# A change to a kernel

A Trainium2 kernel in Tile for eight cores. Each change is traced through the code before it is run; then its result is given, and at the end why.

## The inputs

From the reference program:

~~~python
D_MODEL = 2048
BATCH = 1
SEQ = 512
DEPTH = 2
HEAD_DIM = 128
H_FOX = 6
H_DSA = 6
H_MEM = 4
D_FOX = H_FOX * HEAD_DIM
D_DSA = H_DSA * HEAD_DIM
D_MEMG = H_MEM * HEAD_DIM
D_MIX = D_FOX + D_DSA + D_MEMG
IDX_HEADS = 16
IDX_DIM = 64
INDEX_TOPK = 256
N_MEM = 256
Q_BLOCK = 128
ROPE_THETA = 10000.0
LN_EPS = 1e-5
ALPHA = (2 * DEPTH) ** 0.25
BETA = (8 * DEPTH) ** -0.25
NEG = -1e30
SPLITS = (
    D_FOX, D_FOX, D_FOX, D_FOX, H_FOX,
    D_DSA, D_DSA, D_DSA, D_DSA,
    IDX_HEADS * IDX_DIM, IDX_DIM, IDX_HEADS,
    D_MEMG, D_MEMG,
)
N_IN = sum(SPLITS)
kernel_name = "hybrid_fox_dsa_memory_deepnorm"
_drawn_inputs = setup_float32
def setup_float32(seed: int = 0) -> dict:
    key = jax.random.key(0)
    ks = jax.random.split(key, 8)
    x = jax.random.normal(ks[0], (BATCH, SEQ, D_MODEL), jnp.float32)
    mem = jax.random.normal(ks[1], (BATCH, N_MEM, D_MODEL), jnp.float32)
    w_in = jax.random.normal(ks[2], (DEPTH, D_MODEL, N_IN), jnp.float32) * D_MODEL ** -0.5
    b_forget = 3.0 + 0.5 * jax.random.normal(ks[3], (DEPTH, H_FOX), jnp.float32)
    w_mem_kv = jax.random.normal(ks[4], (DEPTH, D_MODEL, 2 * D_MEMG), jnp.float32) * D_MODEL ** -0.5
    w_out = jax.random.normal(ks[5], (DEPTH, D_MIX, D_MODEL), jnp.float32) * (D_MIX ** -0.5) * BETA
    ln_gain = 1.0 + 0.05 * jax.random.normal(ks[6], (DEPTH, D_MODEL), jnp.float32)
    ln_bias = 0.02 * jax.random.normal(ks[7], (DEPTH, D_MODEL), jnp.float32)
    return {"x": x, "mem": mem, "w_in": w_in, "b_forget": b_forget, "w_mem_kv": w_mem_kv,
            "w_out": w_out, "ln_gain": ln_gain, "ln_bias": ln_bias}
def setup_float32(seed=0):
    import zlib
    import numpy as np
    out = dict(_drawn_inputs(seed))
    spreads = {}
    factors = {'mem': 3.724, 'b_forget': 22.944, 'w_mem_kv': 3.653}
    for name, (base, spread) in spreads.items():
        noise = np.random.default_rng([zlib.crc32(name.encode()), seed]).standard_normal(out[name].shape)
        drawn = base * np.exp(spread * noise) if base else spread * noise
        out[name] = __import__('jax').numpy.asarray(drawn.astype(out[name].dtype))
    for name, factor in factors.items():
        out[name] = (out[name] * factor).astype(out[name].dtype)
    return out
def setup_inputs():
    return {k: jnp.asarray(v).astype(jnp.bfloat16) for k, v in setup_float32(0).items()}
~~~

## The kernel

This version passes the check below.

~~~python
import numpy as np
import ml_dtypes
import concourse.bass as bass
import concourse.tile as tile
from concourse import mybir
BF = mybir.dt.bfloat16
F32 = mybir.dt.float32
ALU = mybir.AluOpType
ACTF = mybir.ActivationFunctionType
AX = mybir.AxisListType
G8 = [list(range(8))]
NEG = -1e30
ALPHA = float((2 * 2) ** 0.25)
EPS = 1e-5
QSCALE = float(128 ** -0.5)
NK = (256, 256, 384, 512)
def input_shard_spec():
    return {}
def _tables():
    def tab(half):
        inv = (np.float32(10000.0) ** (-np.arange(half, dtype=np.float32) / np.float32(half))).astype(np.float32)
        ang = np.arange(512, dtype=np.float32)[:, None] * inv[None, :]
        c, s = np.cos(ang).T, np.sin(ang).T
        return np.concatenate([c, c], 0), np.concatenate([s, s], 0)
    c128, s128 = tab(64)
    c64, s64 = tab(32)
    c64, s64 = np.concatenate([c64, c64], 0), np.concatenate([s64, s64], 0)
    sgn = np.where(np.arange(128) < 64, -1.0, 1.0)[:, None]
    pos = np.arange(512)
    caus = np.where(pos[:, None] >= pos[None, :], 0.0, NEG).astype(np.float32)
    per = np.zeros((8, 128, 3584), np.float32)
    own = np.zeros((8, 128, 130), np.float32)
    for r in range(8):
        dsa = 3 <= r < 6
        per[r, :, 256:768] = c128 if dsa else 1.0
        per[r, :, 768:1280] = s128 * sgn if dsa else 0.0
        m = np.zeros((128, 4, 512), np.float32)
        if r < 6:
            m[:] = caus.reshape(4, 128, 512).transpose(1, 0, 2)
        else:
            m[:, :, 256:] = NEG
        if r < 3:
            for t in range(2):
                for part in range(3):
                    per[r, 32 * part + 2 * r + t, 1280 + t * 128:1280 + t * 128 + 128] = -1.0
        per[r, :, 1536:] = m.reshape(128, 4, 2, 256).transpose(0, 2, 1, 3).reshape(128, 2048)
        rows = (128 * np.arange(4)[:, None] + 16 * r + np.arange(16)[None, :]).reshape(-1)
        for kh in range(2):
            per[r, 64 * kh:64 * kh + 64, 0:256] = caus[rows, 256 * kh:256 * kh + 256]
        own[r, :, 0:64], own[r, :, 64:128] = c64[:, rows], s64[:, rows]
        own[r, :, 128], own[r, :, 129] = not dsa, QSCALE * (not dsa)
    bf = ml_dtypes.bfloat16
    return per.reshape(1024, -1).astype(bf), own.reshape(1024, 130)
def _consts():
    r64 = np.zeros((128, 128), np.float32)
    for b in (0, 64):
        for m in range(32):
            r64[b + m + 32, b + m] = -1.0
            r64[b + m, b + m + 32] = 1.0
    e = np.tile(np.eye(64, dtype=np.float32), (2, 1))
    i1 = np.eye(128, dtype=np.float32)
    hi = np.float32(ml_dtypes.bfloat16(1.0 / QSCALE))
    return np.concatenate([i1, r64, -i1, -hi * i1, -(np.float32(1.0 / QSCALE) - hi) * i1, e], 1).astype(ml_dtypes.bfloat16)
def kernel(tc, ins, outs):
    nc = tc.nc
    x, mem, w_in = ins["x"], ins["mem"], ins["w_in"]
    b_f, w_mem, w_out = ins["b_forget"], ins["w_mem_kv"], ins["w_out"]
    ln_g, ln_b = ins["ln_gain"], ins["ln_bias"]
    out = outs[0]
    per_np, own_np = _tables()
    cst_d = nc.inline_tensor(_consts(), name="cst")
    per_d = nc.inline_tensor(per_np, name="per")
    otab_d = nc.inline_tensor(own_np, name="otab")
    pid = nc.sync.partition_id()
    col_off = nc.sync.snap(256 * pid)
    iq_off = nc.sync.snap(6150 + 128 * pid)
    pid128 = nc.sync.snap(128 * pid)
    ge3 = (pid + 5) // 8
    ge6 = (pid + 2) // 8
    q_off = nc.sync.snap(256 * pid + 2310 * ge3 + 3408 * ge6)
    g_off = nc.sync.snap(2304 + 256 * pid + 2310 * ge3 + 1616 * ge6)
    k_off = nc.sync.snap(768 + 256 * pid + 2310 * ge3)
    m_off = nc.sync.snap(256 * (pid % 2))
    pid32 = nc.sync.snap(32 * pid)
    pe_pid = nc.tensor.partition_id()
    dv_row = nc.vector.snap(16 * nc.vector.partition_id())
    pe_m = nc.tensor.snap(((pe_pid // 3 + 1) % 2) * 2048)
    pe_x = nc.tensor.snap(((pe_pid + 2) // 8) * 4096)
    with (
        tc.sbuf_pool(name="cst", bufs=1) as cp,
        tc.sbuf_pool(name="wts", bufs=1) as wp,
        tc.sbuf_pool(name="act", bufs=1) as ap,
        tc.sbuf_pool(name="wk2", bufs=2) as wk,
        tc.sbuf_pool(name="wk3", bufs=5) as wk3,
        tc.psum_pool(name="pmm", bufs=3) as pmm,
        tc.psum_pool(name="pss", bufs=2) as pss,
        tc.psum_pool(name="ppt", bufs=2) as ppt,
        tc.psum_pool(name="pms", bufs=1) as pms,
    ):
        dma = nc.sync.dma_start
        def put(cc, dsts, srcs, pat="R p f -> S p R f", sizes=None):
            sems = [T["free"].pop(0) for _ in dsts] if cc is T.get("cc") else cc.sems
            inc = [cc.remote_dma_broadcast_einops(d, s, remote_sem=q, repeat=pat, sizes=sizes) for q, d, s in zip(sems, dsts, srcs)]
            for q, n, d in zip(sems, inc, dsts):
                cc.wait_inc(q, n, acquire=[d])
        def gather(dsts, srcs, pat="R p f -> S p R f", sizes=None):
            with tc.collective(replica_groups=G8, shared_outs=list(dsts), sems=len(dsts)) as cc:
                put(cc, dsts, srcs, pat, sizes)
        def alltoall(dst, src):
            with tc.collective(replica_groups=G8, shared_outs=[dst[:]], sems=1) as cc:
                (rs,) = cc.sems
                inc = cc.remote_dma_broadcast_einops(dst[:], src[:], remote_sem=rs, rearrange="R p S f -> S p R f")
                cc.wait_inc(rs, inc, acquire=[dst[:]])
        def gated(ins_, on):
            if on is not None:
                tc.add_manual_dep(ins_.ins, on.ins.name, mybir.DependencyInfo(mybir.DependencyClass.Sync, mybir.DependencyReason.DATA), reason="dma order")
        vw = lambda a: a.rearrange("(t p) n -> p t n", p=128)
        def load(W, nm, l, on=None):
            wi = w_in[l]
            if nm == "sm":
                t = W[nm] = wp.tile([128, 16, 102], BF, name=f"wsm{l}")
                nc.gpsimd.memset(t[:, :, 80:96], 0.0)
                gated(dma(out=t[:, :, 0:80], in_=vw(w_in[l, :, 7174:7254])), on)
                gated(dma(out=t[:, :, 96:102], in_=vw(w_in[l, :, 3072:3078])), on)
            elif nm == "iq":
                t = W[nm] = wp.tile([128, 16, 128], BF, name=f"wiq{l}")
                gated(dma(out=t[:], in_=vw(w_in[l, :, bass.ds(iq_off, 128)])), on)
            elif nm == "o":
                t = W[nm] = wp.tile([128, 16, 256], BF, name="wo")
                gated(dma(out=t[:], in_=vw(w_out[l, :, bass.ds(col_off, 256)])), on)
            elif nm in "qg":
                t = W[nm] = wp.tile([128, 16, 256], BF, name=f"w{nm}{l}")
                gated(dma(out=t[:], in_=vw(w_in[l, :, bass.ds(q_off if nm == "q" else g_off, 256)])), on)
        def load_kv(W, l, on=None, what="kv"):
            for nm in what:
                W[nm] = wp.tile([128, 16, 256], BF, name=f"w{nm}")
            with tc.If(pid < 6) as cmp:
                for nm in what:
                    d = nm == "v"
                    gated(dma(out=W[nm][:], in_=vw(w_in[l, :, bass.ds(k_off + 768 * d, 256)])), on)
            with cmp.Else():
                for nm in what:
                    d = nm == "v"
                    gated(dma(out=W[nm][:], in_=vw(w_mem[l, :, bass.ds(m_off + 512 * d, 256)])), on)
        cst = cp.tile([128, 704], BF, name="cstt")
        dma(out=cst[:, 0:128], in_=cst_d[:, 0:128])
        xr = cp.tile([128, 4, 256], BF, name="xr")
        xv = x[0, :, bass.ds(col_off, 256)].rearrange("(b p) c -> p b c", p=128)
        for hf in range(2):
            dma(out=xr[:, 2 * hf:2 * hf + 2, :], in_=xv[:, 2 * hf:2 * hf + 2, :])
        ident, r64, nident = (cst[:, i * 128:i * 128 + 128] for i in range(3))
        isq, e2 = cst[:, 384:640], cst[:, 640:704]
        WS = [{}, {}]
        bfc = cp.tile([128, 2], BF, name="bfc")
        otab = cp.tile([128, 130], F32, name="otabt")
        lof = otab[:, 128:130]
        mrow = cp.tile([32, 2048], BF, name="mrow")
        pcs = cp.tile([128, 1280], BF, name="pcs")
        cau2, cost, sint = pcs[:, 0:256], pcs[:, 256:768], pcs[:, 768:1280]
        sel = cp.tile([128, 256], BF, name="selt")
        msk = cp.tile([128, 16, 256], BF, name="msk")
        mskF = msk[:].rearrange("p s k -> p (s k)")
        gbc = cp.tile([128, 2, 2], BF, name="gbc")
        gbf = cp.tile([128, 2, 2], F32, name="gbf")
        gbr = cp.tile([128, 2, 256], BF, name="gbr")
        def ln_consts(on):
            for i, src in enumerate((ln_g, ln_b)):
                gated(dma(out=gbc[:, i, :], in_=src[0, bass.ds(col_off, 256)].rearrange("(j p) -> p j", p=128)), on)
                gated(dma(out=gbr[:, i, :], in_=src[1:2, bass.ds(col_off, 256)].to_broadcast([128, 256])), on)
        XM = [cp.tile([128, 2, 16, 256], BF, name=f"XM{hf}") for hf in range(2)]
        XF = [t[:].rearrange("p s t f -> p (s t f)") for t in XM]
        nc.gpsimd.memset(XM[1][:, 1], 0.0)
        bff = cp.tile([128, 2], F32, name="bff")
        mhalf = cp.tile([128, 2], F32, name="mhalf")
        nc.vector.memset(mhalf[:], -0.5)
        qbd = cp.tile([128, 8, 128], BF, name="qbd")
        nc.vector.memset(qbd[:], 0.0)
        csp = cp.tile([128, 512], BF, name="csp")
        nc.vector.memset(csp[:], 0.0)
        smo = cp.tile([128, 64], F32, name="smo")
        nc.vector.memset(smo[:], 0.0)
        T = {}
        ORD = [(j, r) for j in range(2) for r in range(8)]
        fr = slice(64, 70)
        def spread(l, hf, xn):
            pt = [ppt.tile([128, 256], BF, name="xTps", tag="pt") for j in range(2)]
            xo = T["xo", l, hf] = ap.tile([128, 2, 256], BF, name=f"xo{l}{hf}")
            for j in range(2):
                for b in range(2):
                    mm = nc.tensor.transpose(pt[j][:, b * 128:b * 128 + 128], xn[b][:, j * 128:j * 128 + 128], ident)
                if l and j == 0:
                    nc.scalar.activation(out=xo[:, j, :], in_=pt[j][:], func=ACTF.Identity, scale=gbf[:, 0, j:j + 1], bias=gbf[:, 1, j:j + 1])
                elif l:
                    nc.vector.tensor_scalar(out=xo[:, j, :], in0=pt[j][:], scalar1=gbf[:, 0, j:j + 1], scalar2=gbf[:, 1, j:j + 1],
                                            op0=ALU.mult, op1=ALU.add)
                elif j == 0:
                    nc.scalar.copy(xo[:, j, :], pt[j][:])
                else:
                    nc.vector.tensor_copy(xo[:, j, :], pt[j][:])
            return mm
        def send(l, hfs):
            gather([XM[hf][:, 0, j * 8:j * 8 + 8, :] for hf in hfs for j in range(2)], [T["xo", l, hf][:, j, :] for hf in hfs for j in range(2)])
        def mem_T():
            ps = ppt.tile([128, 16, 32], BF, name="mTps", tag="pt")
            for j in range(2):
                for r in range(8):
                    mm = nc.tensor.transpose(ps[:, j * 8 + r, :], mrow[:, (2 * r + j) * 128:(2 * r + j) * 128 + 128], ident[0:32, 0:32])
            mo = ap.tile([128, 16, 32], BF, name="mTo", tag="xo10")
            nc.vector.tensor_copy(mo[:], ps[:])
            return mo, mm
        def mem_send(mo):
            gather([XM[0][:, 1, j * 8:j * 8 + 8, :].rearrange("p t (r f) -> p t r f", f=32) for j in range(2)],
                   [mo[:, j * 8:j * 8 + 8, :] for j in range(2)], "R p t f -> S p t R f")
        def small(l):
            W = WS[l]
            xw = ap.tile([128, 16, 64], BF, name="xw", tag="ft1")
            pk = pss.tile([128, 512], F32, name="pk", tag="s")
            wsm = W["sm"]
            for hf in range(2):
                for j in range(2):
                    nc.vector.tensor_copy(xw[:, j * 8:j * 8 + 8, hf * 32:hf * 32 + 32].rearrange("p t (b q) -> p t b q", b=2),
                                          XM[hf][:, 0, j * 8:j * 8 + 8, :].rearrange("p t (b q) -> p t b q", b=2)[:, :, :, bass.ds(dv_row, 16)])
            for n, (j, r) in enumerate(ORD):
                xs = xw[:, j * 8 + r, :]
                mm = nc.tensor.matmul(pk[0:102, 0:64], wsm[:, 2 * r + j, :], xs, start=n == 0, stop=n == 15, skip_group_check=True)
            ikb = ap.tile([64, 64], BF, name="ikb")
            nc.scalar.copy(ikb[:], pk[0:64, 0:64])
            iwb = ap.tile([128, 64], BF, name="iwb")
            nc.scalar.copy(iwb[64:80, :], pk[64:80, 0:64])
            pk2 = ppt.tile([128, 512], F32, name="pk2", tag="pt")
            nc.tensor.matmul(pk2[0:64, 128:192], r64[0:64, 0:64], ikb[:], start=True, stop=True, skip_group_check=True)
            nc.tensor.matmul(pk2[0:64, 64:80], iwb[64:80, :], ident[64:80, 64:80], start=True, stop=True, skip_group_check=True)
            ika = ap.tile([64, 64], F32, name="ika")
            nc.vector.tensor_tensor(ika[:], pk[0:64, 0:64], otab[0:64, 0:64], op=ALU.mult)
            ikc = ap.tile([64, 64], F32, name="ikc")
            nc.vector.tensor_tensor(ikc[:], pk2[0:64, 128:192], otab[0:64, 64:128], op=ALU.mult)
            nc.vector.tensor_tensor(smo[0:64, :], ika[:], ikc[:], op=ALU.add)
            nc.scalar.copy(smo[fr, :], pk[96:102, 0:64])
            sma = T["sma", l] = ap.tile([128, 8, 64], F32, name="sma")
            gather([sma[:]], [smo[:]])
            wsl = ap.tile([128, 8], F32, name="wsl")
            iwv = pk2[0:64, 64:80].rearrange("p (j t) -> p t j", t=2)
            for t in range(2):
                nc.vector.tensor_copy(wsl[t * 64:t * 64 + 64, :], iwv[:, t])
            wd = T["wd", l] = ap.tile([128, 8, 64], BF, name="wd")
            (nc.gpsimd if l else nc.vector).tensor_tensor(wd[:], e2.unsqueeze(1).to_broadcast([128, 8, 64]), wsl[:].unsqueeze(2).to_broadcast([128, 8, 64]), op=ALU.mult)
        def small_q(l):
            W = WS[l]
            pi = pss.tile([128, 512], F32, name="pi", tag="s")
            for hf in range(2):
                for n, (j, r) in enumerate(ORD):
                    mm = nc.tensor.matmul(pi[:, hf * 256:hf * 256 + 256], W["iq"][:, 2 * r + j, :], XM[hf][:, 0, j * 8 + r, :],
                                          start=hf == 0 and n == 0, stop=n == 15, skip_group_check=True)
            iqs = ap.tile([128, 8, 4, 16], BF, name="iqs")
            nc.scalar.copy(iqs[:], pi[:].rearrange("p (h s f) -> p s h f", h=4, s=8))
            iqr = T["iqr", l] = ap.tile([128, 8, 64], BF, name="iqr")
            alltoall(iqr, iqs[:].rearrange("p s h f -> p s (h f)"))
        def index(l):
            iqr, sma, wd = (T[n, l] for n in ("iqr", "sma", "wd"))
            pri = pss.tile([128, 512], F32, name="prq", tag="s")
            T["pri", l] = nc.tensor.matmul(pri[:], r64, iqr[:].rearrange("p s f -> p (s f)"), start=True, stop=True)
            c_, s_ = (otab[:, o:o + 64].unsqueeze(1).to_broadcast([128, 8, 64]) for o in (0, 64))
            ia = ap.tile([128, 8, 64], F32, name="ia", tag="ft0")
            nc.vector.tensor_tensor(ia[:], iqr[:], c_, op=ALU.mult)
            ic = ap.tile([128, 8, 64], F32, name="ic", tag="ft1")
            nc.vector.tensor_tensor(ic[:], pri[:].rearrange("p (s f) -> p s f", s=8), s_, op=ALU.mult)
            for t in range(2):
                sl = slice(t * 64, t * 64 + 64)
                (nc.gpsimd if l and t else nc.vector).tensor_tensor(qbd[sl, :, sl], ia[sl], ic[sl], op=ALU.add)
            ki = ap.tile([128, 4, 8, 16], BF, name="ki")
            kiv = sma[0:64].rearrange("p r (h f) -> p h r f", h=4)
            nc.vector.tensor_copy(ki[0:64], kiv)
            nc.scalar.copy(ki[64:128], kiv)
            kif = ki[:].rearrange("p h r f -> p (h r f)")
            psc = pms.tile([128, 512], F32, name="psc", tag="ms")
            for j in range(8):
                p = (ppt if j % 2 else pss).tile([128, 512], F32, name="pix", tag="pt" if j % 2 else "s")
                T["px", l, j] = nc.tensor.matmul(p[:], qbd[:, j, :], kif, start=True, stop=True)
                rl = wk.tile([128, 512], BF, name="rl")
                if j % 2 == 0:
                    nc.scalar.activation(out=rl[:], in_=p[:], func=ACTF.Relu)
                else:
                    nc.vector.tensor_scalar(out=rl[:], in0=p[:], scalar1=0.0, scalar2=None, op0=ALU.max)
                for kh in range(2):
                    nc.tensor.matmul(psc[kh * 64:kh * 64 + 64, 0:256], wd[:, j, :], rl[:, kh * 256:kh * 256 + 256],
                                     start=j == 0, stop=j == 7, skip_group_check=True)
            sco = T["sco", l] = ap.tile([128, 256], F32, name="sco")
            nc.vector.tensor_tensor(sco[:], psc[:, 0:256], cau2, op=ALU.add)
        def topk(l):
            sco = T["sco", l]
            srt = ap.tile([128, 128], F32, name="srt")
            wrk = ap.tile([128, 256], F32, name="wrk")
            for it in range(16):
                nc.vector.max(out=srt[:, it * 8:it * 8 + 8], in_=sco[:] if it == 0 else wrk[:])
                if it < 15:
                    mm = nc.vector.match_replace(out=wrk[:], in_to_replace=srt[:, it * 8:it * 8 + 8],
                                                 in_values=sco[:] if it == 0 else wrk[:], imm_value=-3e38)
                if it == 4:
                    T["tk", l] = mm
            oth = ap.tile([64, 128], F32, name="oth")
            nc.vector.tensor_copy(oth[:], srt[64:128, :])
            mx = ap.tile([64, 128], F32, name="mx")
            nc.vector.tensor_tensor(mx[:], srt[0:64, :], oth[:, ::-1], op=ALU.max)
            thr = ap.tile([128, 1], F32, name="thr")
            thm = ap.tile([64, 1], F32, name="thm")
            nc.vector.tensor_reduce(out=thm[:], in_=mx[:], axis=AX.X, op=ALU.min)
            for kh in range(2):
                nc.vector.tensor_scalar(out=thr[kh * 64:kh * 64 + 64, :], in0=thm[:], scalar1=-1e29, scalar2=None, op0=ALU.max)
            T["thr"] = thr
        def decay(l):
            zv = T["sma", l][fr].rearrange("p r (h f) -> p h r f", h=4)
            if l == 0:
                nc.vector.tensor_copy(bff[fr, :], bfc[fr, :])
            v4 = lambda t: t[fr].rearrange("p (h r f) -> p h r f", h=4, r=8)
            lf = wk.tile([128, 512], F32, name="lf", tag="fc")
            gated(nc.vector.tensor_scalar(out=v4(lf), in0=zv, scalar1=bff[fr, l:l + 1], scalar2=0.0, op0=ALU.add, op1=ALU.min), T["px", l, 7])
            za = wk.tile([128, 512], F32, name="za", tag="fa")
            gated(nc.scalar.activation(out=v4(za), in_=zv, func=ACTF.Abs, bias=bff[fr, l:l + 1]), T["px", l, 7])
            nc.scalar.activation(out=za[fr], in_=za[fr], func=ACTF.Exp, scale=-1.0)
            nc.scalar.activation(out=za[fr], in_=za[fr], func=ACTF.Ln, bias=1.0)
            pre = wk.tile([128, 1], F32, name="pre")
            gated(nc.scalar.activation(out=pre[fr, :], in_=za[fr, 0:1], func=ACTF.Exp), T["kli", l])
            cum = wk.tile([128, 512], F32, name="cum", tag="fa")
            gated(nc.vector.tensor_tensor_scan(out=cum[fr], data0=lf[fr], data1=za[fr], initial=0.0, op0=ALU.add, op1=ALU.subtract), T["tk", l])
            gated(nc.scalar.copy(csp[fr, :], cum[fr]), T["kli", l])
            res = wk.tile([128, 512], F32, name="res", tag="fc")
            nc.gpsimd.tensor_tensor(res[fr], cum[fr], csp[fr, :], op=ALU.subtract)
            mdb = ap.tile([128, 512], BF, name="mdb")
            nc.gpsimd.tensor_copy(mdb[fr], res[fr])
            T["dec"] = nc.gpsimd.tensor_tensor(res[fr], res[fr], mdb[fr], op=ALU.subtract)
            gated(nc.scalar.copy(csp[0:6, :], mdb[fr]), T["vc", l])
            gated(nc.scalar.copy(csp[32:38, :], res[fr]), T["vc", l])
        def send_mask(l):
            mb = ap.tile([128, 256], BF, name="mb")
            T["mb", l] = mm = nc.vector.tensor_scalar(out=mb[:], in0=T["sco", l][:], scalar1=T["thr"][:], scalar2=NEG, op0=ALU.is_lt, op1=ALU.mult)
            gated(mm, T["dec"])
            gather([msk[:, 0:8, :]], [mb[:]], "R (g p) k -> S (R p) g k", sizes={"p": 16})
        def proj(l, hf, what):
            W = WS[l]
            X = XM[hf]
            tb = lambda t: t[:, 256 * hf:256 * hf + 256].unsqueeze(1).to_broadcast([128, 2, 256])
            v2 = lambda t: t.rearrange("p (h f) -> p h f", h=2)
            def mms(nm, own):
                p = pmm.tile([128, 512], F32, name=f"p{nm}", tag="mm")
                for h in range(2):
                    for n, (j, r) in enumerate(ORD):
                        c = (j * 8 + r) * 256
                        rhs = X[:, 0, j * 8 + r, :] if own else XF[hf][:, c:c + 4352][:, bass.ds(pe_x, 256)]
                        mm = nc.tensor.matmul(p[:, h * 256:h * 256 + 256], W[nm][:, 2 * r + j, h * 128:h * 128 + 128], rhs,
                                              start=h == 0 and n == 0, stop=n == 15, skip_group_check=True)
                        if h == 0 and n == 8:
                            T["on", l, hf, nm] = mm
                        if nm == "g" and hf and (h, n) == (1 - l, 0):
                            gated(mm, T["mk", l])
                        if l and not hf and (nm, h, n) in (("q", 0, 14), ("g", 0, 0)):
                            gated(mm, T["xt", 1])
                        if not hf and (nm, h, n) == (("g", 0, 10), ("k", 0, 8))[l]:
                            gated(mm, T["px", l, 1])
                        if l and not hf and (nm, h, n) == ("g", 1, 0):
                            gated(mm, T["pri", 1])
                return p, mm
            if what == 'q':
                qT = T["q", l, hf] = ap.tile([128, 2, 512], BF, name=f"qT{hf}")
                p, mm = mms("q", True)
                qb = wk.tile([128, 512], BF, name="qb")
                nc.scalar.mul(qb[:], p[:], QSCALE)
                rb = wk.tile([128, 512], BF, name="rb")
                nc.scalar.copy(rb[0:64], qb[64:128])
                nc.scalar.copy(rb[64:128], qb[0:64])
                qa = wk.tile([128, 512], BF, name="qa", tag="ba")
                eng = nc.gpsimd if hf else nc.vector
                eng.tensor_tensor(v2(qa[:]), v2(qb[:]), tb(cost), op=ALU.mult)
                eng.tensor_tensor(v2(rb[:]), v2(rb[:]), tb(sint), op=ALU.mult)
                eng.tensor_tensor(qT[:, 0, :], qa[:], rb[:], op=ALU.add)
                for i in range(2):
                    nc.tensor.matmul(p[:], isq[:, i * 128:i * 128 + 128], qb[:], start=False, stop=i == 1, skip_group_check=True)
                nc.scalar.activation(out=qT[:, 1, :], in_=p[:], func=ACTF.Copy, scale=lof[:, 1:2])
            if what == 'g':
                gs = T["g", l, hf] = ap.tile([128, 512], BF, name=f"gs{hf}")
                p, mm = mms("g", True)
                th = wk.tile([128, 512], F32, name="th", tag="fa")
                nc.scalar.activation(out=th[:], in_=p[:], func=ACTF.Tanh, scale=0.5)
                if hf:
                    gf = p
                else:
                    gf = wk.tile([128, 512], F32, name="gf", tag="fc")
                    nc.scalar.copy(gf[:], p[:])
                nc.vector.scalar_tensor_tensor(out=gs[:], in0=th[:], scalar=1.0, in1=gf[:], op0=ALU.add, op1=ALU.mult)
            if what == 'k':
                kT = T["k", l, hf] = ap.tile([128, 512], BF, name=f"kT{hf}")
                p, mm = mms("k", False)
                if l and hf == 0:
                    load(W, "o", l, mm)
                kb = wk.tile([128, 512], BF, name="kb", tag="qb")
                nc.scalar.copy(kb[:], p[:])
                rb = wk.tile([128, 512], BF, name="rb")
                nc.scalar.copy(rb[0:64], kb[64:128])
                nc.scalar.copy(rb[64:128], kb[0:64])
                ka = wk.tile([128, 512], BF, name="ka", tag="ba")
                nc.gpsimd.tensor_tensor(v2(ka[:]), v2(kb[:]), tb(cost), op=ALU.mult)
                nc.gpsimd.tensor_tensor(v2(rb[:]), v2(rb[:]), tb(sint), op=ALU.mult)
                nc.gpsimd.tensor_tensor(kT[:], ka[:], rb[:], op=ALU.add)
                if hf == 0:
                    kL = T["kl", l] = ap.tile([128, 512], BF, name="kL")
                    nc.tensor.matmul(p[:], nident, kb[:], start=False, stop=True, skip_group_check=True)
                    T["kli", l] = nc.scalar.activation(out=kL[:], in_=p[:], func=ACTF.Copy, scale=lof[:, 0:1])
            if what == 'v':
                V = T["v", l, hf] = ap.tile([128, 2, 256], BF, name=f"V{hf}")
                p, mm = mms("v", False)
                vb = wk.tile([128, 512], BF, name="vb", tag="qb")
                nc.scalar.copy(vb[:], p[:])
                pvt = ppt.tile([128, 2, 256], BF, name="pvt", tag="pt")
                for h in range(2):
                    for st in range(2):
                        nc.tensor.transpose(pvt[:, st, h * 128:h * 128 + 128], vb[:, h * 256 + st * 128:h * 256 + st * 128 + 128], ident)
                T["vc", l] = nc.scalar.copy(V[:], pvt[:])
        def attend(l, hf, mid=lambda: None):
            qT, kL = T["q", l, hf], T["kl", l]
            yT = [ap.tile([128, 256], BF, name=f"yT{hf}{b}") for b in range(2)]
            def scores(b, h, on=None):
                nk = NK[b]
                rows = slice(h * 256 + (b % 2) * 128, h * 256 + (b % 2) * 128 + 128)
                h2 = slice(h * 256, h * 256 + 256)
                S = (pmm if h else pss).tile([128, 512], F32, name="S", tag="mm" if h else "s")
                def acc(k0, k1, a, k, **kw):
                    return nc.tensor.matmul(S[:, k0:k1], a, k, start=kw.get("first", False), stop=False, skip_group_check=True)
                gated(acc(0, nk, sel[:, h * 128:h * 128 + 128], csp[:, 0:nk], first=True), on)
                acc(0, 256, qT[:, 0, rows], T["k", l, 0][:, h2])
                acc(0, 256, qT[:, 1, rows], T["k", l, 0][:, h2])
                mm = acc(0, 256, qT[:, 0, rows], kL[:, h2])
                if hf:
                    mm = acc(256, nk, qT[:, 0, rows], T["k", l, 1][:, h * 256:h * 256 + nk - 256])
                return b, h, rows, S, mm
            def mask(unit, on=None):
                b, h, rows, S, mm = unit
                nk = NK[b]
                for kh in range(1 + hf):
                    n, c = min(256, nk - kh * 256), (kh * 4 + b) * 256
                    mk = nc.tensor.matmul(S[:, kh * 256:kh * 256 + n], ident, mskF[:, c:c + 2048 + n][:, bass.ds(pe_m, n)],
                                          start=False, stop=True, skip_group_check=True)
                    gated(mk, on)
                if b == 1 and h == 1:
                    T["mk", l] = mk
            def softmax(unit):
                b, h, rows, S, mm = unit
                nk = NK[b]
                nkt = nk // 128
                nm = wk3.tile([128, 1], F32, name="nm")
                nc.vector.tensor_reduce(out=nm[:], in_=S[:, 0:nk], axis=AX.X, op=ALU.max, negate=True)
                P = wk3.tile([128, 512], BF, name="P")
                sm = wk3.tile([128, 1], F32, name="sm")
                nc.scalar.activation(out=P[:, 0:nk], in_=S[:, 0:nk], func=ACTF.Exp, bias=nm[:], accum_out=sm[:])
                ri = wk3.tile([128, 1], F32, name="ri")
                nc.vector.reciprocal(ri[:], sm[:])
                D = wk3.tile([128, 128], BF, name="D")
                nc.vector.tensor_scalar(out=D[:], in0=ident, scalar1=ri[:], scalar2=0.5 / ALPHA, op0=ALU.mult, op1=ALU.mult)
                PT = ppt.tile([128, 4, 128], F32, name="PT", tag="pt")
                for kt in range(nkt):
                    nc.tensor.matmul(PT[:, kt, :], P[:, kt * 128:kt * 128 + 128], D[:], start=True, stop=True)
                PTs = wk3.tile([128, 4, 128], BF, name="PTs")
                nc.scalar.copy(PTs[:, 0:nkt], PT[:, 0:nkt])
                for kt in range(nkt):
                    T["pv"] = nc.tensor.matmul(PT[:, 0, :], T["v", l, kt // 2][:, kt % 2, h * 128:h * 128 + 128], PTs[:, kt, :],
                                               start=kt == 0, stop=kt == nkt - 1, skip_group_check=True)
                T["yv"] = nc.vector.tensor_tensor(yT[b % 2][:, h * 128:h * 128 + 128], PT[:, 0, :], T["g", l, hf][:, rows], op=ALU.mult)
            units = [scores(2 * hf + b, h) for b in range(2) for h in range(2)]
            if hf:
                for u in units:
                    mask(u)
            mid()
            for u in units:
                if not hf:
                    mask(u, units[-1][-1])
                softmax(u)
            ya = T["y", l, hf] = [ap.tile([128, 8, 256], BF, name=f"yall{hf}{b}") for b in range(2)]
            if hf == 0:
                gather([t[:] for t in ya], [t[:] for t in yT])
            T["yT", hf] = yT
        def outz(l, hf, bs, pool, part=None):
            xo = T["xo", l, hf]
            z = pool.tile([128, 512], F32, name="z", tag={id(pms): "ms", id(pmm): "mm", id(pss): "s"}[id(pool)])
            for i, b in enumerate(bs):
                zb = T["z", l, 2 * hf + b] = z[:, i * 256:i * 256 + 256]
                for j in range(2):
                    gated(nc.tensor.matmul(zb[:, j * 128:j * 128 + 128], xo[:, j, b * 128:b * 128 + 128], ident,
                                           start=i == 0 and j == 0, stop=False, skip_group_check=True), T["mk", l])
            for b in bs:
                mm = outk(l, hf, b, range(11 if part else 16))
            return mm
        def outk(l, hf, b, ks):
            W, yall = WS[l], T["y", l, hf]
            for k in ks:
                h, r = divmod(k, 8)
                mm = nc.tensor.matmul(T["z", l, 2 * hf + b], yall[b][:, r, h * 128:h * 128 + 128], W["o"][:, 2 * r + h, :],
                                      start=False, stop=k == 15, skip_group_check=True)
                if not hf and (b, k) == (1, 0):
                    gated(mm, T["pv"])
                if k == 11 and ks[0] == 11:
                    gated(mm, T["xt", 0])
            return mm
        def stats(l, bs, on=None):
            n = len(bs)
            st = ap.tile([128, 6 * n], F32, name=f"st{bs[0]}{n}")
            for i, b in enumerate(bs):
                mm = nc.vector.bn_stats(out=st[:, i * 6:i * 6 + 6], in_=T["z", l, b])
                gated(mm, on)
            put(T["cc"], [T["sta", l, bs[0]][:]], [st[:]])
            return mm
        def norm(l, bs):
            n, nm = len(bs), f"{bs[0]}{len(bs)}"
            zb, sta = [T["z", l, b] for b in bs], T["sta", l, bs[0]]
            mv = ap.tile([128, n, 2], F32, name=f"mv{nm}")
            for i in range(n):
                nc.vector.bn_aggr(out=mv[:, i, :], in_=sta[:, :, i * 6:i * 6 + 6])
            var = ap.tile([128, n], F32, name=f"var{nm}")
            vi = nc.vector.tensor_scalar(out=var[:], in0=mv[:, :, 1], scalar1=EPS / (ALPHA * ALPHA), scalar2=None, op0=ALU.add)
            rs = ap.tile([128, n], F32, name=f"rs{nm}")
            T["vi"] = vi
            nc.gpsimd.tensor_tensor(rs[:], var[:], mhalf[:, 0:n], op=ALU.pow)
            if l:
                T["nrm", bs[0]] = mv, rs, vi
            else:
                hf = bs[0] // 2
                nmr = ap.tile([128, 2], F32, name=f"nmr{hf}")
                nc.vector.scalar_tensor_tensor(out=nmr[:], in0=mv[:, :, 0], scalar=-1.0, in1=rs[:], op0=ALU.mult, op1=ALU.mult)
                xn = T["xn", hf] = [ap.tile([128, 256], BF, name=f"xn{hf}{i}") for i in range(2)]
                nc.vector.tensor_scalar(out=xn[1][:], in0=zb[1], scalar1=mv[:, 1, 0:1], scalar2=rs[:, 1:2], op0=ALU.subtract, op1=ALU.mult)
                nc.scalar.activation(out=xn[0][:], in_=zb[0], func=ACTF.Identity, scale=rs[:, 0:1], bias=nmr[:, 0:1])
        def gain(b, on):
            mv, rs, vi = T["nrm", b]
            t = T["ft", b] = ap.tile([128, 256], F32, name=f"ft{b}", tag=f"ft{b % 2}")
            mm = nc.vector.scalar_tensor_tensor(out=t[:], in0=T["z", 1, b], scalar=mv[:, 0, 0:1], in1=gbr[:, 0, :], op0=ALU.subtract, op1=ALU.mult)
            gated(mm, on)
            return mm
        def final(b, on=None):
            mv, rs, vi = T["nrm", b]
            fo = ap.tile([128, 256], BF, name=f"fo{b}", tag=f"xn{b // 2}{b % 2}")
            mm = nc.vector.scalar_tensor_tensor(out=fo[:], in0=T["ft", b][:], scalar=rs[:, 0:1], in1=gbr[:, 1, :], op0=ALU.mult, op1=ALU.add)
            gated(mm, on)
            put(T["cc"], [T["fin", b]], [fo[:]])
            return mm
        def store(b):
            nc.sync.dma_start(out=out[0, b * 128:b * 128 + 128, :], in_=T["fin", b].rearrange("p r c -> p (r c)"))
        def warm(n, on):
            w = pmm.tile([128, 512], F32, name="warm", tag="mm")
            for _ in range(n):
                gated(nc.tensor.matmul(w[:], qbd[:, 0, :], qbd[:, 0:4, :], start=True, stop=True, skip_group_check=True), on)
        with tc.block(schedule_with_timeline_sim=True):
            load(WS[0], "q", 0)
            spread(0, 0, (xr[:, 0, :], xr[:, 1, :]))
            mm = spread(0, 1, (xr[:, 2, :], xr[:, 3, :]))
            warm(8, mm)
            send(0, (0, 1))
            gated(dma(out=mrow[:], in_=mem[0, bass.ds(pid32, 32), :]), mm)
            gated(dma(out=cst[:, 128:704], in_=cst_d[:, 128:704]), mm)
            load(WS[0], "iq", 0, mm)
            load(WS[0], "sm", 0, mm)
            gated(dma(out=bfc[fr, :], in_=b_f.rearrange("l h -> h l")), mm)
            gated(dma(out=otab[:], in_=otab_d[bass.ds(pid128, 128), :]), mm)
            gated(dma(out=pcs[:], in_=per_d[bass.ds(pid128, 128), 0:1280]), mm)
            proj(0, 0, "q")
            mo, mm = mem_T()
            load(WS[0], "g", 0, mm)
            for l in range(2):
                if l == 0:
                    small_q(l)
                    small(l)
                    mem_send(mo)
                    proj(0, 1, "q")
                else:
                    small_q(l)
                    small(l)
                    proj(l, 0, "q")
                index(l)
                topk(l)
                if l:
                    proj(l, 0, "g")
                if l == 0:
                    proj(l, 0, "g")
                    on = T["on", 0, 0, "g"]
                    load_kv(WS[0], 0, on)
                    gated(dma(out=sel[:], in_=per_d[bass.ds(pid128, 128), 1280:1536]), on)
                    gated(dma(out=msk[:, 8:16, :].rearrange("p s k -> p (s k)"), in_=per_d[bass.ds(pid128, 128), 1536:3584]), on)
                    load(WS[0], "o", 0, on)
                    for nm in ("sm", "iq", "q", "g"):
                        load(WS[1], nm, 1, on)
                    ln_consts(on)
                proj(l, 0, "k")
                proj(l, 0, "v")
                decay(l)
                send_mask(l)
                if l:
                    proj(l, 1, "q")
                for w in "kv":
                    proj(l, 1, w)
                if l == 0:
                    load_kv(WS[1], 1, T["mb", 0], "k")
                attend(l, 0)
                if l == 0:
                    load_kv(WS[1], 1, T["yv"], "v")
                attend(l, 1, lambda: proj(l, 1, "g"))
                y1 = [t[:] for t in T["y", l, 1]]
                yT = [t[:] for t in T["yT", 1]]
                if l == 0:
                    for b in (0, 2):
                        T["sta", 0, b] = ap.tile([128, 8, 12], F32, name=f"sta{b}")
                    nxt = [XM[hf][:, 0, j * 8:j * 8 + 8, :] for hf in range(2) for j in range(2)]
                else:
                    for b in range(4):
                        T["sta", 1, b] = ap.tile([128, 8, 6], F32, name=f"std{b}")
                    for hf in range(2):
                        fin = wp.tile([128, 2, 8, 256], BF, name=f"fin{hf}", tag=("wq0", "wg0")[hf])
                        for b in range(2):
                            T["fin", 2 * hf + b] = fin[:, b]
                    nxt = [T["fin", b] for b in range(4)]
                sta = [v[:] for k, v in T.items() if k[:2] == ("sta", l)]
                with tc.collective(replica_groups=G8, shared_outs=[*y1, *sta, *nxt], sems=2 + len(sta) + len(nxt)) as cc:
                    T["cc"], T["free"] = cc, list(cc.sems)
                    if l == 0:
                        put(cc, y1, yT)
                        gated(nc.vector.tensor_copy(gbf[:], gbc[:]), T["mk", 0])
                        outz(0, 0, (0,), pms)
                        outz(0, 0, (1,), pmm)
                        outz(0, 1, (0,), pmm)
                        outz(0, 1, (1,), pss, True)
                        for hf in range(2):
                            stats(0, (2 * hf, 2 * hf + 1), T["vi"] if hf else None)
                            norm(0, (2 * hf, 2 * hf + 1))
                            T["xt", hf] = spread(1, hf, T["xn", hf])
                            put(cc, nxt[2 * hf:2 * hf + 2], [T["xo", 1, hf][:, j, :] for j in range(2)])
                            if hf == 0:
                                outk(0, 1, 1, range(11, 16))
                                warm(7, T["xt", 0])
                    else:
                        put(cc, y1[:1], yT[:1])
                        outz(1, 0, (0,), pms)
                        stats(1, (0,))
                        put(cc, y1[1:], yT[1:])
                        outz(1, 0, (1,), pmm)
                        norm(1, (0,))
                        mm = gain(0, T["nrm", 0][2])
                        stats(1, (1,), final(0, mm))
                        outz(1, 1, (0,), pmm)
                        norm(1, (1,))
                        mm = gain(1, T["nrm", 1][2])
                        mm = stats(1, (2,), mm)
                        final(1, mm)
                        outz(1, 1, (1,), pmm)
                        norm(1, (2,))
                        mm = gain(2, T["nrm", 2][2])
                        mm = stats(1, (3,), mm)
                        final(2, mm)
                        norm(1, (3,))
                        gain(3, T["nrm", 3][2])
                        final(3)
                        for b in range(3):
                            store(b)
                    T["cc"] = None
                if l:
                    store(3)
~~~

## The check

Each version is built for the chip and then run in the instruction-level simulator with its race detector on. The run must end, and the outputs must be finite and agree with the reference within bounds. A version can fail by a data race, a semaphore race, a deadlock, NaN or inf, wrong values, a read of memory that it has not written, or a refusal by the build. The simulator fills memory that was never written with NaN and refuses most reads of bytes that still belong to an earlier tile. Tile gives a tile its slot at its first write; tiles of one tag take their slots in the order in which the code first writes them, while other ready work may be reordered; a deadlock over slots is found when the kernel is built.

## Change 1, to the kernel above

~~~diff
--- before.py
+++ after.py
@@ -2,6 +2,8 @@
 import ml_dtypes
 import concourse.bass as bass
 import concourse.tile as tile
+from concourse.libnrt import PhysicalAddress, logical_to_physical_core_id
+from concourse.replica_groups import get_dma_mask_from_physical
 from concourse import mybir
 BF = mybir.dt.bfloat16
 F32 = mybir.dt.float32
@@ -106,6 +108,16 @@
         def gather(dsts, srcs, pat="R p f -> S p R f", sizes=None):
             with tc.collective(replica_groups=G8, shared_outs=list(dsts), sems=len(dsts)) as cc:
                 put(cc, dsts, srcs, pat, sizes)
+        def push(cc, dst, src):
+            q = T["free"].pop(0)
+            for arm in tc.SwitchCoreId([mybir.EngineType.Pool], n=128):
+                rank = arm.logical % 8
+                phys = [logical_to_physical_core_id(arm.logical - rank + r, arm.node_id_4) for r in range(8)]
+                to = PhysicalAddress.from_phys(phys[0], node_id=arm.node_id_4)
+                masks = [get_dma_mask_from_physical(p, phys[0]) for p in phys]
+                cc.remote_dma(dst[:, rank, :], src, remote_sem=q, pid=to.pnc, routing_id=to.rid, dma_engine_mask=masks[rank])
+                if rank == 0:
+                    cc.wait_inc(q, sum(m.bit_count() for m in masks), acquire=[dst])
         def alltoall(dst, src):
             with tc.collective(replica_groups=G8, shared_outs=[dst[:]], sems=1) as cc:
                 (rs,) = cc.sems
@@ -537,7 +549,7 @@
             fo = ap.tile([128, 256], BF, name=f"fo{b}", tag=f"xn{b // 2}{b % 2}")
             mm = nc.vector.scalar_tensor_tensor(out=fo[:], in0=T["ft", b][:], scalar=rs[:, 0:1], in1=gbr[:, 1, :], op0=ALU.mult, op1=ALU.add)
             gated(mm, on)
-            put(T["cc"], [T["fin", b]], [fo[:]])
+            push(T["cc"], T["fin", b], fo[:])
             return mm
         def store(b):
             nc.sync.dma_start(out=out[0, b * 128:b * 128 + 128, :], in_=T["fin", b].rearrange("p r c -> p (r c)"))
@@ -614,9 +626,13 @@
                             T["fin", 2 * hf + b] = fin[:, b]
                     nxt = [T["fin", b] for b in range(4)]
                 sta = [v[:] for k, v in T.items() if k[:2] == ("sta", l)]
+                if l:
+                    outz(1, 0, (0,), pms)
+                    outz(1, 0, (1,), pmm)
+                    break
                 with tc.collective(replica_groups=G8, shared_outs=[*y1, *sta, *nxt], sems=2 + len(sta) + len(nxt)) as cc:
                     T["cc"], T["free"] = cc, list(cc.sems)
-                    if l == 0:
+                    if True:
                         put(cc, y1, yT)
                         gated(nc.vector.tensor_copy(gbf[:], gbc[:]), T["mk", 0])
                         outz(0, 0, (0,), pms)
@@ -631,30 +647,28 @@
                             if hf == 0:
                                 outk(0, 1, 1, range(11, 16))
                                 warm(7, T["xt", 0])
-                    else:
-                        put(cc, y1[:1], yT[:1])
-                        outz(1, 0, (0,), pms)
-                        stats(1, (0,))
-                        put(cc, y1[1:], yT[1:])
-                        outz(1, 0, (1,), pmm)
-                        norm(1, (0,))
-                        mm = gain(0, T["nrm", 0][2])
-                        stats(1, (1,), final(0, mm))
-                        outz(1, 1, (0,), pmm)
-                        norm(1, (1,))
-                        mm = gain(1, T["nrm", 1][2])
-                        mm = stats(1, (2,), mm)
-                        final(1, mm)
-                        outz(1, 1, (1,), pmm)
-                        norm(1, (2,))
-                        mm = gain(2, T["nrm", 2][2])
-                        mm = stats(1, (3,), mm)
-                        final(2, mm)
-                        norm(1, (3,))
-                        gain(3, T["nrm", 3][2])
-                        final(3)
-                        for b in range(3):
-                            store(b)
                     T["cc"] = None
-                if l:
-                    store(3)
+        with tc.collective(replica_groups=G8, shared_outs=[*y1, *sta, *nxt], sems=2 + len(sta) + len(nxt)) as cc:
+            T["cc"], T["free"] = cc, list(cc.sems)
+            put(cc, y1[:1], yT[:1])
+            stats(1, (0,))
+            put(cc, y1[1:], yT[1:])
+            norm(1, (0,))
+            mm = gain(0, T["nrm", 0][2])
+            stats(1, (1,), final(0, mm))
+            outz(1, 1, (0,), pmm)
+            norm(1, (1,))
+            mm = gain(1, T["nrm", 1][2])
+            mm = stats(1, (2,), mm)
+            final(1, mm)
+            outz(1, 1, (1,), pmm)
+            norm(1, (2,))
+            mm = gain(2, T["nrm", 2][2])
+            mm = stats(1, (3,), mm)
+            final(2, mm)
+            norm(1, (3,))
+            gain(3, T["nrm", 3][2])
+            final(3)
+        with tc.If(pid == 0):
+            for b in range(4):
+                store(b)
~~~

### Trace

1. Hunks in order.
 - Imports: `PhysicalAddress`, `logical_to_physical_core_id`, `get_dma_mask_from_physical`.
 - New `push`: pops one semaphore from `T["free"]`, opens a 128-arm switch on Pool, sends `src` to `dst[:, rank, :]` of rank 0 of the group, and waits only in arms of rank 0.
 - `final`: `put` becomes `push`, on `T["fin", b]` and `fo`.
 - Layer 1: `outz(1, 0, (0,), pms)` and `outz(1, 0, (1,), pmm)` move in front of the collective, then `break`. `if l == 0:` becomes `if True:`.
 - The layer 1 tail leaves `tc.block` for a collective of its own. The four stores go under `tc.If(pid == 0)`, after that collective.

2. Control flow. At l = 0, `if l:` is false and the collective runs as before, ending in `T["cc"] = None`. At l = 1 the two `outz` are traced and `break` leaves the `for`; the `with tc.block` body then ends normally. `y1`, `sta`, `nxt`, `yT` are locals of `kernel` and hold their l = 1 values: `sta` has four entries, `nxt` four `fin` views. `norm` has a local `sta` of its own and does not overwrite the outer one. Names are sound.

3. Does the semaphore list run short? `sems=2 + len(sta) + len(nxt)` gives 2 + 4 + 4 = 10. Pops: `put(cc, y1[:1], ...)` 1, four `stats` 4, `put(cc, y1[1:], ...)` 1, four `push` 4. That is 10. `T["cc"]` is set before the first `put`, so `cc is T.get("cc")` holds, and each transfer has its own semaphore.

4. Shapes in `push`. `fin` is [128, 2, 8, 256], so `fin[:, b]` is [128, 8, 256] and `dst[:, rank, :]` is [128, 256], matching `fo`. Rank 0 fills bytes 0..511 of each partition's 4096-byte view, rank 3 bytes 1536..2047, rank 7 bytes 3584..4095. The eight pieces are disjoint and cover the view. The old pattern `"R p f -> S p R f"` laid the data out the same way, so `p r c -> p (r c)` in `store` still puts rank r at column 256r.

5. Rank mapping. For logical 11, rank = 3 and the group base is 11 - 3 = 8; `phys[0]` is core 8 of that group. For logical 0, the base is 0 and the destination is the core itself. For logical 127, rank = 7 and base = 120. The column index `rank` agrees with `col_off = 256 * pid` when pid is the rank within the group, which `G8` sets as 0..7.

6. Semaphore total. Each sender uses `masks[rank]`, the mask from its own physical core to `phys[0]`; the waiter adds `m.bit_count()` over all eight masks, computed by the same call. The Trainium skill says, under DMA, that a completion counts participating SDMA engines and only the full count means all data has landed. The wait is for the sum over eight senders, so it cannot pass while one share is missing, given one increment per engine of the mask. The body of `remote_dma` is not printed; its increment per mask bit is left open.

7. Could increments on the wrong core be left unwaited? All eight DMAs address rank 0, and rank 0 alone waits. On ranks 1..7 the semaphore `q` receives nothing, so a missing wait leaves nothing outstanding there.

8. Can the wait inside Pool's arm stall the group? Suppose it blocks rank 0's Pool in `push` 0 until all eight pieces arrive. A peer's piece 0 needs `sta` 0 from every core. Rank 0 has sent its `sta` 0 by then, because its own `fo` 0 needs `rs`, which needs the gathered `sta` 0. Peers issue the same Pool program, so whatever precedes their `push` 0 also precedes rank 0's. The same holds for b = 1: `stats(1, (1,), final(0, mm))` sends `sta` 1 before `norm(1, (1,))` allows `fo` 1. For b = 3, `sta` 3 goes out at `mm = stats(1, (3,), mm)`, ahead of `final(3)`. No cycle. The gate passed to `stats` is the VectorE instruction `mm` returned by `final`, not the switch.

9. Destination readiness. `fin{hf}` takes tags `wq0` and `wg0`: 16·256·2 = 8192 bytes, and `fin` is 2·8·256·2 = 8192 bytes. The old occupants are layer 0 weights, read in layer 0 projections. A remote write must not hit rank 0's copy early; `shared_outs=[*y1, *sta, *nxt]` still declares these views to the collective, and that closes it.

10. Moved `outz`. It reads `T["xo", 1, 0]`, `T["y", 1, 0]` and `WS[1]["o"]`. `T["y", 1, 0]` was gathered in `attend(1, 0)`; `o` was loaded at `proj(1, 0, "k")`. `T["pv"]` and `T["mk", 1]` come from `attend(1, 1)`, traced earlier. Nothing is read before its writer.

11. PSUM slots. Tag `mm` has 3 slots; z(1,0,1), z(1,1,0) and z(1,1,1) take three, the first inside the block, the other two after it. Before them come `proj(1, 1, "g")` and two `S` tiles, all with readers that end inside `attend`. Tag `ms` has one slot: z(1,0,0) follows layer 1 `psc`, read by `sco`. Total banks 3 + 2 + 2 + 1 = 8, unchanged, so the pools still fit; and with these readers no slot waits on a later tile.

12. Manual edges across the block boundary: `outz(1, 1, ...)` is gated on `T["mk", 1]`, traced inside `tc.block`. Is an edge over a control boundary accepted? `load_kv` already gates DMAs inside `tc.If` on instructions outside it, so an edge across an `If` boundary exists. The boundary of `tc.block` itself is not shown by any line, so a small build risk stays.

13. The stores. `fin` is read only at rank 0, after `acquire=[dst]` in its arm and after the collective; the read is ordered. The removed early stores carried no wait that others needed. `fo` tiles have four distinct tags (`xn00`, `xn01`, `xn10`, `xn11`) and no later writer, so a remote read still in flight meets no overwrite.

14. On ranks 1..7, `out` is no longer written. Previously all eight cores stored the full result. Which core's output the check reads is in lines left out, so no failure can be placed there from the printed text. `pid == 0` has the form of `pid < 6`, already used in `tc.If`; the comparison's support is not shown.

15. Weighing: no certain fault on the printed lines. The riskiest new access is rank 0's store of pieces sent by seven peers; `cc.wait_inc(q, sum(m.bit_count() for m in masks), acquire=[dst])` closes it. Remaining doubts are the builder's treatment of a wait in one arm of the switch, and unwritten outputs on the other cores. The forecast is a pass, with moderate confidence.

Verdict before the run: it passes the check (chance of passing: 64 in 100).

### Result

The version passed the check.

## Why change 1 passed

A near version read memory that it had not written, or went out of bounds:

~~~text
concourse.bass_interp.WorkerFailure: Worker process crashed during simulation: 2 (exit code 1), 3 (exit code 1), 4 (exit code 1), 5 (exit code 1), 6 (exit code 1), 7 (exit code 1), 8 (exit code 1)
Worker 2 raised RuntimeError: Attempt to read data for sbuf tensor fin0_1971 (id: 297) accessed memory that's potentially conflicting with
- wq0_154 (line 144, id: 24)
(The other workers' errors are in this exception's `raised`, and on stderr.)
~~~

From that version to this one:

~~~diff
--- before.py
+++ after.py
@@ -670,5 +670,5 @@
             gain(3, T["nrm", 3][2])
             final(3)
-            for b in range(3):
+        with tc.If(pid == 0):
+            for b in range(4):
                 store(b)
-        store(3)
~~~

The riskiest place is the store of `fin`. `push` sends each core's `fo` only to `phys[0]`, so just the group's first core ever receives data in `T["fin", b]`. On cores 1 to 7 the `fin` tiles take the slots of tags `wq0` and `wg0`, and nothing writes them afterwards. There, `store(b)` would read bytes that still belong to the layer 0 weights.

`with tc.If(pid == 0):` around the four stores prevents that. The near version stored on every core: `for b in range(3)` and then `store(3)`. Seven of eight workers, 2 to 8, crashed, and worker 2's message names `fin0` against `wq0`. The unlisted worker 1 is likely core 0. The original kernel stored on all cores safely because `put` broadcast `fo` to every core.

On core 0 the reads are ordered by `cc.wait_inc(q, sum(m.bit_count() for m in masks), acquire=[dst])`: this declares the total over all eight senders, and later reads of `dst` wait for it. The deciding rule, that most reads of bytes still held by an earlier tile are refused, comes from the check and the message; which cores are written comes from the code.

On a chip. No chip run of this version is shown, and a pass in the simulator leaves that open.

The trace in hindsight. The forecast was right. Step 13 decided it: `fin` "is read only at rank 0", after the acquire. It never says that the other cores' `fin` is unwritten, and step 15 credits only the `wait_inc` line, leaving the `If` out.

Step 7 is false in "On ranks 1..7 the semaphore `q` receives nothing": no remote count arrives, but the join of the arms pads `q` there up to the largest total.

Step 8 supposes a Pool block; `wait_inc` by default executes nothing, so the question falls away. Step 10 is false in placing `T["mk", 1]` in `attend(1, 1)`: its units have b = 2 and 3, so `if b == 1 and h == 1:` holds only in `attend(1, 0)`. That call too is traced before the moved `outz`, so the step's conclusion stands. Step 6 left the increments of `remote_dma`, step 12 the edges over the block boundary and step 14 the output that is read on lines not printed; the pass settles them for this check.

To carry over. When a broadcast to all cores becomes a send to one, check that every later read of the destination buffer is confined to the core that receives it, since the others' slots still hold the earlier tile.
